# A change to a kernel

A Trainium2 kernel in Tile. Each change is traced through the code before it is run; then its result is given, and at the end why.

## The inputs

From the reference program:

~~~python
D_MODEL = 2048
BATCH = 1
SEQ = 256
DEPTH = 2
EPS = 1e-6
F32 = jnp.float32
N_GROUPS = 4
GROUP_WIDTH = D_MODEL // N_GROUPS
CHUNK = 64
GLA_HEADS = 4
GLA_DV = GROUP_WIDTH // GLA_HEADS
GLA_DK = GLA_DV // 2
GLA_GATE_RANK = 16
GLA_GATE_NORMALIZER = 16.0
RET_HEADS = 4
RET_DK = GROUP_WIDTH // RET_HEADS
RET_DV = GROUP_WIDTH // RET_HEADS
RET_ROT_BASE = 10000.0
SWA_Q_HEADS = 8
SWA_KV_HEADS = 2
SWA_HD = GROUP_WIDTH // SWA_Q_HEADS
WINDOW = 128
ROPE_THETA = 500000.0
ROPE_DIM = SWA_HD // 4
HG_HEADS = 4
HG_EXPAND = GROUP_WIDTH // HG_HEADS
HG_DV = GROUP_WIDTH // HG_HEADS
D_FF = ((8 * D_MODEL + 3 * 256 - 1) // (3 * 256)) * 256
IN_WIDTH = sum(IN_SPLITS)
kernel_name = "hymba_style_gla_ret_swa_hgrn2_adaln"
_drawn_inputs = setup_inputs
def setup_inputs(seed: int = 0) -> dict:
    key = jax.random.key(seed)
    ks = jax.random.split(key, 20)
    def nrm(k, shape, scale):
        return jax.random.normal(k, shape, F32) * scale
    return {
        "x": nrm(ks[0], (BATCH, SEQ, D_MODEL), 1.0),
        "c": nrm(ks[1], (BATCH, D_MODEL), 1.0),
        "positions": jnp.broadcast_to(jnp.arange(SEQ, dtype=jnp.int32), (BATCH, SEQ)),
        "w_ada": nrm(ks[2], (DEPTH, D_MODEL, 6 * D_MODEL), 0.5 * D_MODEL ** -0.5),
        "b_ada": nrm(ks[3], (DEPTH, 6 * D_MODEL), 0.02),
        "norm1_w": 1.0 + nrm(ks[4], (DEPTH, D_MODEL), 0.02),
        "w_in": nrm(ks[5], (DEPTH, D_MODEL, IN_WIDTH), D_MODEL ** -0.5),
        "gla_gate_w2": nrm(ks[6], (DEPTH, GLA_GATE_RANK, GLA_HEADS * GLA_DK), GLA_GATE_RANK ** -0.5),
        "gla_gate_b2": nrm(ks[7], (DEPTH, GLA_HEADS * GLA_DK), 0.1),
        "gla_norm_w": 1.0 + nrm(ks[8], (DEPTH, GLA_DV), 0.02),
        "swa_sinks": nrm(ks[9], (DEPTH, SWA_Q_HEADS), 0.5),
        "hgrn_lb": nrm(ks[10], (DEPTH, HG_HEADS * HG_EXPAND), 1.0),
        "hgrn_norm_w": 1.0 + nrm(ks[11], (DEPTH, HG_DV), 0.02),
        "w_out": nrm(ks[12], (DEPTH, D_MODEL, D_MODEL), D_MODEL ** -0.5),
        "norm2_w": 1.0 + nrm(ks[13], (DEPTH, D_MODEL), 0.02),
        "w_ffn_in": nrm(ks[14], (DEPTH, D_MODEL, 2 * D_FF), D_MODEL ** -0.5),
        "w_ffn_down": nrm(ks[15], (DEPTH, D_FF, D_MODEL), D_FF ** -0.5),
        "final_norm_w": 1.0 + nrm(ks[16], (D_MODEL,), 0.02),
    }
def setup_inputs(seed=0):
    import zlib
    import numpy as np
    out = dict(_drawn_inputs(seed))
    spreads = {}
    factors = {'norm1_w': 5.935,
     'gla_gate_b2': 8.0,
     'gla_norm_w': 8.0,
     'swa_sinks': 64.0,
     'hgrn_lb': 7.325,
     'hgrn_norm_w': 8.0,
     'norm2_w': 6.787,
     'final_norm_w': 8.41}
    for name, (base, spread) in spreads.items():
        noise = np.random.default_rng([zlib.crc32(name.encode()), seed]).standard_normal(out[name].shape)
        drawn = base * np.exp(spread * noise) if base else spread * noise
        out[name] = __import__('jax').numpy.asarray(drawn.astype(out[name].dtype))
    for name, factor in factors.items():
        out[name] = (out[name] * factor).astype(out[name].dtype)
    return out
~~~

## The kernel

This version passes the check below. Parts that the changes do not touch are left out, as marked.

~~~python
import math
from collections import deque
from contextlib import ExitStack
import numpy as np
import concourse.bass as bass
import concourse.tile as tile
from concourse import mybir
from concourse._compat import with_exitstack
F32 = mybir.dt.float32
F32R = mybir.dt.float32r
I32 = mybir.dt.int32
U8 = mybir.dt.uint8
AF = mybir.ActivationFunctionType
ALU = mybir.AluOpType
AX = mybir.AxisListType
P = 128
S = 256
NT = 2
D = 2048
KT = D // P
L = 2
W_IN = 6416
DFF = 5632
NFC = DFF // 512
EPS = 1e-6
HGC = 128.0 ** -0.5
TWO_PI = 2.0 * math.pi
MAGIC = 12582912.0
C1 = 6.28125
# ... lines 30 to 37 stand in the diff
    CF[_n] = (_o, _o + _w)
# ... lines 39 to 46 stand in the diff
    cf[:, CF["ident"][0]:CF["ident"][1]] = np.eye(P)
    i = np.arange(S)
    dd = np.zeros((P, 4, S))
    for h in range(4):
        lg = math.log1p(-(2.0 ** (-5 - h)))
        rel = i[None, :] - j[:, None]
        dd[:, h] = np.where(rel >= 0, np.exp(lg * np.maximum(rel, 0)), 0.0) * 128.0 ** -0.5
# ... lines 54 to 63 left out
    for lv in range(7):
        B = 1 << lv
# ... lines 66 to 70 left out
def decoder(ctx: ExitStack, tc: tile.TileContext, x_d, c_d, pos_d, w_ada, b_ada, n1_d, w_in, w2_d, b2_d,
# ... lines 72 to 75 left out
    con = ctx.enter_context(tc.tile_pool(name="con", bufs=1))
    big = ctx.enter_context(tc.tile_pool(name="big", bufs=NBIG))
    rawp = ctx.enter_context(tc.tile_pool(name="rawp", bufs=NRAW))
    hlp = ctx.enter_context(tc.tile_pool(name="hlp", bufs=LA + 1))
# ... lines 80 to 82 left out
    mps = ctx.enter_context(tc.tile_pool(name="mps", bufs=4, space=PS))
# ... lines 84 to 87 left out
    def T4(shape, dt=F32, n="t"):
        return big.tile(shape, dt, tag="T", name=nm(n))
    def T2(shape, dt=F32, n="u"):
        return two.tile(shape, dt, tag="U", name=nm(n))
    def SM(shape, n="s"):
        return sm.tile(shape, F32, tag="s%d" % int(np.prod(shape[1:])), name=nm(n))
    def MB(shape, n="m"):
        return mps.tile(shape, F32, tag="m", name=nm(n))
# ... lines 96 to 148 stand in the diff
        V.tensor_tensor(out=m, in0=c0, in1=c1, op=ALU.max)
        e = SM([P, 2, 4])
# ... lines 151 to 156 stand in the diff
        V.tensor_tensor(out=e, in0=e, in1=s.unsqueeze(1).to_broadcast([P, 2, 4]), op=ALU.mult)
        V.tensor_tensor(out=lbt[:, 0], in0=e[:, 0], in1=e[:, 0], op=ALU.subtract)
        V.tensor_tensor(out=lbt[:, 1], in0=e[:, 0], in1=e[:, 1], op=ALU.add)
        V.tensor_tensor(out=lbt[:, 1], in0=lbt[:, 1], in1=e[:, 0], op=ALU.subtract)
        V.tensor_scalar(out=omt, in0=lbt, scalar1=-1.0, scalar2=1.0, op0=ALU.mult, op1=ALU.add)
    cosr = con.tile([P, NT, 64], F32, name="cosr")
    sinr = con.tile([P, NT, 64], F32, name="sinr")
    nsinr = con.tile([P, NT, 64], F32, name="nsinr")
    coss = con.tile([P, NT, 8], F32, name="coss")
    sins = con.tile([P, NT, 8], F32, name="sins")
    nsins = con.tile([P, NT, 8], F32, name="nsins")
# ... lines 168 to 173 stand in the diff
            for t in range(NT):
                V.tensor_scalar(out=ang[:, t], in0=f, scalar1=pf[:, t:t + 1], scalar2=None, op0=ALU.mult)
            kk = T2([P, NT, n], n="kk")
            V.tensor_scalar(out=kk, in0=ang, scalar1=1.0 / TWO_PI, scalar2=MAGIC, op0=ALU.mult, op1=ALU.add)
            V.tensor_scalar(out=kk, in0=kk, scalar1=-MAGIC, scalar2=None, op0=ALU.add)
# ... lines 179 to 188 stand in the diff
    total = [0.0]
    def plan_block(W, r0, c0, w):
        plan.append((W, r0, c0, w))
        where[W.offset, W.shape, r0, c0] = total[0]
        total[0] += w / 256.0
    cur = [None]
    def split(src, hi, lo, act=False):
        if act:
            A.activation(hi, src, AF.Copy)
        else:
            V.tensor_copy(hi, src)
        V.tensor_tensor(out=lo, in0=src, in1=hi.bitcast(F32), op=ALU.subtract)
    def prepare():
        if cur[0] is None:
            cur[0] = [plan.popleft(), 0]
        (W, r0, c0, w), i = cur[0]
        key = (W.offset, r0, c0, w)
        raw = rawp.tile([P, 2, w], F32, tag="raw", name=nm("raw"))
        nc.sync.dma_start(raw, W[r0 + 2 * i * P:r0 + 2 * (i + 1) * P, c0:c0 + w].rearrange("(k p) n -> p k n", p=P))
        hi = hlp.tile([P, 2, w], F32R, tag="whi", name=nm("whi"))
        lo = hlp.tile([P, 2, w], F32R, tag="wlo", name=nm("wlo"))
        split(raw, hi, lo, act=True)
        ready.append((key, i, hi, lo))
        cur[0] = None if i else [cur[0][0], 1]
# ... lines 213 to 220 stand in the diff
    bg = deque()
    pos = [0.0, 0.0]
    quiet = [False]
    urgent = deque()
    mixq = deque()
    later = []
    done = set()
    def require(*key):
        while key not in done:
            if later:
                later.pop(0)[2]()
            else:
                bg.popleft()[1]()
    def flush_bg():
        while bg:
            bg.popleft()[1]()
        while later:
            later.pop(0)[2]()
    def flush_urgent():
        while urgent:
            urgent.popleft()()
# ... lines 242 to 269 left out
    def block(hi4, lo4, W, r0, c0, w, ps, first, last):
        for i in range(2):
            wh, wl = next_piece(W, r0, c0, w, i)
            for kk in range(2):
                k = 2 * i + kk
                st, sp = first and k == 0, last and k == 3
                for t in range(NT):
                    xh = hi4[:, k, t * P:(t + 1) * P]
                    xl = lo4[:, k, t * P:(t + 1) * P]
                    o = ps[t][:, :w]
                    TE.matmul(o, xh, wh[:, kk], start=st, stop=False)
                    TE.matmul(o, xh, wl[:, kk], start=False, stop=False)
                    TE.matmul(o, xl, wh[:, kk], start=False, stop=sp)
# ... lines 283 to 288 stand in the diff
            for kk in range(2):
                k = 2 * i + kk
                st, sp = first and k == 0, last and k == 3
                for f in range(4):
                    o = ps[f // 2][:, (f % 2) * S:(f % 2 + 1) * S]
                    a = wh[:, kk, f * P:(f + 1) * P]
                    b = wl[:, kk, f * P:(f + 1) * P]
# ... lines 296 to 301 left out
    def ada(l, c0, pair, on_pool, finish, defer, dl):
        st = {}
        w = 512 if pair else 1024
        np_ = 1024 // w
        def unit(k):
# ... lines 307 to 312 left out
            raw = rawp.tile([P, np_, w], F32, tag="raw", name=nm("raw"))
            rows_ = w_ada[l, k * P:(k + 1) * P, :]
            if pair:
                src = rows_[:, c0 - c0 % D:c0 - c0 % D + 2 * D]
                nc.sync.dma_start(raw, src.rearrange("p (j n) -> p j n", j=2)[:, :, c0 % D:c0 % D + w])
            else:
                nc.sync.dma_start(raw[:, 0], rows_[:, c0:c0 + w])
            ck = cond[:, k:k + 1]
            if k == 0:
                V.tensor_scalar(out=st["a"], in0=raw, scalar1=ck, scalar2=None, op0=ALU.mult)
# ... lines 323 to 333 stand in the diff
        for k in range(KT):
            bg.append((dl, lambda k=k: unit(k)))
    def ada_pair(l, which, g, on_pool, dl, defer=6):
        base = 0 if which == 1 else 6144
        sv, av = colv[l, "s%d" % which], colv[l, "a%d" % which]
        r = ROWS["n1" if which == 1 else "n2"] + 16 * l
        def fin(acc, accb):
            if defer:
# ... lines 342 to 354 stand in the diff
            V.scalar_tensor_tensor(out=av[:, c], in0=ps[:, 1], scalar=1.0, in1=cols[:, r + 4 * g:r + 4 * g + 4],
                                   op0=ALU.add, op1=ALU.mult)
        ada(l, base + 512 * g, True, on_pool, fin, defer, dl)
    gates = {}
# ... lines 359 to 396 stand in the diff
            for k2 in range(2):
                ps = MB([P, 2, S])
                for kk in range(2):
                    for t in range(NT):
# ... lines 401 to 410 stand in the diff
                    k = c * 4 + 2 * k2 + kk
                    A.activation(h[:, kk], pss[k2][:, kk], AF.Identity, scale=av[:, k:k + 1], bias=sv[:, k:k + 1])
# ... lines 413 to 418 stand in the diff
        for h in range(4):
            TE.transpose(ps[:, h], y[:, h * P:(h + 1) * P], ident)
        return lambda: split(ps, mt[0][:, :, t * P:(t + 1) * P], mt[1][:, :, t * P:(t + 1) * P], act=True)
    def head_norm(o, gs, mt, t):
        sq = T2([P, 512], n="sq")
        ss = SM([P, 4])
        for h in range(4):
            A.activation(sq[:, h * P:(h + 1) * P], o[:, h * P:(h + 1) * P], AF.Square, accum_out=ss[:, h:h + 1])
        A.activation(ss, ss, AF.Sqrt, scale=1.0 / P, bias=eps)
# ... lines 428 to 455 left out
    def gated(qT, kT, Pf, nft, v, gs, mt, work):
        hpf = 4 // nft
        F = nft * S
        Sx, kds, At = work
# ... lines 460 to 470 left out
        pss = []
# ... lines 472 to 488 left out
        for lv in range(7):
            B = 1 << lv
            kd = kds[(lv + 1) % 2]
            pl, pr = halves(p2, B)
# ... lines 493 to 530 left out
            def prev(ps=ps, lv=lv, B=B):
                al, ar = halves(At.rearrange("p h t i -> p (h t i)"), B)
# ... lines 533 to 538 left out
        V.tensor_tensor(out=qd, in0=qT[:, :, P:2 * P], in1=Pf[:, :, P:2 * P], op=ALU.mult)
# ... lines 540 to 550 left out
        ps = MB([P, 4, P])
# ... lines 552 to 555 left out
        yield
        def o_of(t):
            o = MB([P, 512], n="o")
            for hd in range(4):
                cs = slice(hd * P, (hd + 1) * P)
                if t == 1:
                    TE.matmul(o[:, cs], Ax[:, hd], v[:, 0, cs], start=True, stop=False)
# ... lines 563 to 570 stand in the diff
        G.memset(Sx, 1.0)
        return Sx, kds, T4([P, 4, NT, P], n="A")
    def gate_evac(ps, gs, l, which, n0, n):
        def one(t):
            A.activation(gs[:, t, n0:n0 + n], ps[t][:, 0:n], AF.Silu)
            if which is not None:
                g = gs[:, t, n0:n0 + n].rearrange("p (h d) -> p h d", d=P)
# ... lines 578 to 581 left out
    def copy_evac(ps, v, n0=0, n=512):
        for t in range(NT):
            urgent.append(lambda t=t: A.activation(v[:, t], ps[t][:, n0:n0 + n], AF.Copy))
    def start_mix(make):
        urgent.append(lambda: mixq.append(make()))
    def chunk(act, W, c0, w, ps):
        for g in range(4):
            block(act[0][g], act[1][g], W, g * 512, c0, w, ps, g == 0, g == 3)
        flush_urgent()
    def mixed_tiles():
# ... lines 592 to 598 stand in the diff
                TE.transpose(rT_ps[:, t * P:(t + 1) * P], r0[:, t], ident)
            rT = con.tile([16, S], F32, tag="rT", name=nm("rT"))
            A.activation(rT, rT_ps, AF.Copy)
            yield
            z = MB([P, 2, S])
# ... lines 604 to 610 stand in the diff
            A.activation(Pf, zz, AF.Abs)
# ... lines 612 to 618 stand in the diff
            yield
            yield from gated(qT, kT, Pf, 2, v, gs, mt, work)
        return mix
    def gla(act, l):
        W = w_in[l]
        ps = [DB() for _ in range(2)]
# ... lines 625 to 634 left out
        gs = T4([P, NT, 512], n="gg")
# ... lines 636 to 640 left out
        r0 = SM([P, NT, 16], n="r0")
# ... lines 642 to 647 left out
    def rotate(ps, co, si, ns, nh, half, dst, width):
        src = ps.rearrange("p (h d) -> p h d", d=width)
        n = 2 * half
        tmp = T2([P, nh, n], n="rt")
        V.tensor_tensor(out=tmp[:, :, 0:half], in0=src[:, :, half:n], in1=ns.unsqueeze(1).to_broadcast([P, nh, half]),
                        op=ALU.mult)
        V.tensor_tensor(out=tmp[:, :, half:n], in0=src[:, :, 0:half], in1=si.unsqueeze(1).to_broadcast([P, nh, half]),
                        op=ALU.mult)
# ... lines 656 to 658 left out
        G.tensor_tensor(out=dst[:, :, 0:n], in0=dst[:, :, 0:n], in1=tmp, op=ALU.add)
    def transposed(dst, src_of):
        pss = []
# ... lines 662 to 670 left out
    def retn(act, l):
        W = w_in[l]
        rot = []
        for c0 in (1552, 2064):
# ... lines 675 to 693 left out
        gs = T4([P, NT, 512], n="rg")
        gate_evac(psg, gs, l, None, 0, 512)
        mt = mixed_tiles()
        def mix():
# ... lines 698 to 701 left out
            pss = []
# ... lines 703 to 726 left out
    def swa(act, l):
        W = w_in[l]
        ps = [DB() for _ in range(NT)]
# ... lines 730 to 751 left out
        def mix():
# ... lines 753 to 757 left out
            for t in range(NT):
# ... lines 759 to 762 left out
                def at(h):
                    return sc[h // hpt][:, h % hpt]
# ... lines 765 to 802 left out
                def pv(b, pT):
# ... lines 804 to 832 left out
    def add_x(ps, t, c, sq, key):
        cs = slice(c * 512, (c + 1) * 512)
        tmp = T2([P, 512], n="tmp")
        gt = gates[key + (c // 2,)][:, (c % 2) * 512:(c % 2 + 1) * 512]
        V.tensor_tensor(out=tmp, in0=ps, in1=gt, op=ALU.mult)
        V.tensor_tensor(out=xt[t][:, cs], in0=xt[t][:, cs], in1=tmp, op=ALU.add)
        if sq:
            ssq_part(t, c)
        if fnw:
            x_c = xt[t][:, cs]
            V.tensor_tensor(out=x_c, in0=x_c, in1=fnw[c // 2][:, (c % 2) * 512:(c % 2 + 1) * 512], op=ALU.mult)
    fnw = []
    colv = {}
    for l in range(L):
# ... lines 847 to 853 stand in the diff
        if l == 0:
            for g in range(4):
                for c0, w in FIRST:
# ... lines 857 to 863 stand in the diff
                    plan_block(w_in[l], g * 512, c0, w)
        for c0, w in ((3600, 512), (4112, 256),
                      (1552, 512), (2064, 512), (2576, 512), (3088, 512)):
            for g in range(4):
                plan_block(w_in[l], g * 512, c0, w)
        for cp in range(2):
# ... lines 870 to 874 left out
        for f0, n in PIECES:
# ... lines 876 to 900 left out
    def hg_tiles():
        return T4([P, 4, S], n="hq"), T4([P, 4, S], n="hf"), T4([P, 4, S], n="hk"), T4([P, NT, 512], n="hv")
    def hgrn(act, nsteps, l):
        W = w_in[l]
        pq = [DB() for _ in range(2)]
        pf = [DB() for _ in range(2)]
# ... lines 907 to 915 stand in the diff
            if g == 3:
                for i in range(2):
                    urgent.append(lambda i=i: ev_q(i))
            block_T(hi, lo, W, g * 512, 4880, pf, g == 0, g == 3)
# ... lines 920 to 927 stand in the diff
        work = gated_work(4)
        pg = [DB() for _ in range(NT)]
        chunk(act, W, 5904, 512, pg)
        gs = T4([P, NT, 512], n="hg")
        gate_evac(pg, gs, l, 1, 0, 512)
        mt = mixed_tiles()
        start_mix(lambda: gated(qT, kT, Pf, 4, v, gs, mt, work))
        return mt
    def first_groups(act, nsteps, l, per_group):
        W = w_in[l]
        pq = [DB() for _ in range(2)]
        pf = [DB() for _ in range(2)]
        qT, Pf, kT, v = hg_tiles()
        ev_q, ev_f, ev_k = tail_hg(l, pq, pf, qT, Pf, kT)
        gs = T4([P, NT, 512], n="hg")
        qk = T4([P, 4, S], n="gqk")
        av = T4([P, NT, 512], n="gv")
        ag = T4([P, NT, 512], n="gg")
        r0 = SM([P, NT, 16], n="r0")
        def add_to(dst, ps, g, post=None):
# ... lines 948 to 955 left out
        def gated_silu(which, n):
            def f(d):
                A.activation(d, d, AF.Silu)
                d3 = d.rearrange("p (h d) -> p h d", d=P)
                G.tensor_tensor(out=d3, in0=d3, in1=nwb[:, l, which, :].unsqueeze(1).to_broadcast([P, n // P, P]),
                                op=ALU.mult)
            return f
# ... lines 963 to 970 stand in the diff
                for i in range(2):
                    urgent.append(lambda i=i: ev_q(i))
            block_T(hi, lo, W, g * 512, 4880, pf, g == 0, g == 3)
# ... lines 974 to 980 stand in the diff
                if c0 == 0:
                    block_T(hi, lo, W, g * 512, c0, ps, True, True)
                else:
                    block(hi, lo, W, g * 512, c0, w, ps, True, True)
                for t in range(NT):
                    d, post = {5392: (v[:, t], None), 5904: (gs[:, t], gated_silu(1, 512)),
                               0: (qk[:, 2 * t:2 * t + 2], None if t else scale_q), 512: (av[:, t], None),
                               1024: (ag[:, t, 0:256], gated_silu(0, 256)), 1280: (ag[:, t, 256:512], gated_silu(0, 256))}[c0]
                    src = ps[t][:, 0:min(w, 512)]
                    if c0 == 0:
                        src = src.rearrange("p (f t) -> p f t", f=2)
                    if c0 == 1280:
                        src = ps[t][:, 0:256]
                        urgent.append(lambda t=t, ps=ps, g=g: add_to(r0[:, t], ps[t][:, 256:272], g))
                    urgent.append(lambda d=d, src=src, g=g, post=post: add_to(d, src, g, post))
                if g == 3 and c0 == 5392:
                    for i in range(2):
                        urgent.append(lambda i=i: ev_k(i))
                if g == 3 and c0 == 0:
                    start_mix(lambda: gated(qT, kT, Pf, 4, v, gs, mtg, work))
            flush_urgent()
        start_mix(gla_mix(l, r0, qk[:, 0:2], qk[:, 2:4], av, ag, mta))
        return mtg, mta
    ODD = tuple(range(1, 13, 2))
    HALF = tuple(range(1, KT, 2))
# ... lines 1006 to 1043 stand in the diff
        m1 = retn(act, l)
        flush_urgent()
        mts = {3: m3, 0: m0, 1: m1, 2: m2}
        for cp in range(2):
            pss = []
            for ci in range(2):
                c = cp * 2 + ci
                while len(urgent) > 2 - 2 * ci:
# ... lines 1052 to 1057 stand in the diff
            if cp == 0:
                drain()
# ... lines 1060 to 1079 stand in the diff
                pg = [DB() for _ in range(NT)]
                pu = [DB() for _ in range(NT)]
                sg = []
                def silu(pg=pg, sg=sg):
                    for t in range(NT):
                        s_ = T2([P, 512], n="sg")
# ... lines 1086 to 1101 stand in the diff
                    silu()
                    chunk(act, w_fi[l], DFF + c * 512, 512, pu)
                hi = T4([P, 4, S], F32R, n="ah")
                lo = T4([P, 4, S], F32R, n="al")
                def act_steps(pu=pu, sg=sg, hi=hi, lo=lo):
                    V.tensor_tensor(out=sg[0], in0=pu[0], in1=sg[0], op=ALU.mult)
                    yield
# ... lines 1109 to 1115 left out
                st = act_steps()
# ... lines 1117 to 1120 left out
            if f0 == 0:
                for h in range(2):
                    require("g", l, 2, h)
            if l == L - 1 and f0 == 8:
                for h in range(2):
                    ft = T4([P, 1024], n="fnw")
                    nc.scalar.dma_start(ft, fnw_d[h * 1024:(h + 1) * 1024].rearrange("(o n) -> o n", o=1).to_broadcast([P, 1024]))
# ... lines 1128 to 1152 stand in the diff
    import concourse.bacc as bacc
    from concourse.bass_utils import run_bass_kernel_spmd
    nc = bacc.Bacc("TRN2", target_bir_lowering=False, num_devices=1)
    cf = const_tables()
    arrays, args = {}, []
    for name in _INS:
# ... lines 1159 to 1161 left out
        args.append(nc.dram_tensor(n, a.shape, mybir.dt.from_np(a.dtype), kind="ExternalInput").ap())
# ... lines 1163 to 1167 left out
~~~

## The check

Each version is built for the chip and then run in the instruction-level simulator with its race detector on. The run must end, and the outputs must be finite and agree with the reference within bounds. A version can fail by a data race, a semaphore race, a deadlock, NaN or inf, wrong values, a read of memory that it has not written, or a refusal by the build. The simulator fills memory that was never written with NaN and refuses most reads of bytes that still belong to an earlier tile. Tile gives a tile its slot at its first write; tiles of one tag take their slots in the order in which the code first writes them, while other ready work may be reordered; a deadlock over slots is found when the kernel is built. The race detector takes semaphore waits and drains, with what follows from them, as order. Queue order serves between TensorE's matmuls and transposes, except in the row-tile case below; on another engine it does not order a compute instruction's write after an earlier compute instruction's read, whatever the distance. It also counts as data races, when nothing orders them, two engines on one PSUM bank and 32-partition quadrant, reads included; two matmuls from different row tiles of one tiling mode into one bank and quadrant; and two Pool instructions in which different Q7 cores both read or both write the same 16 partitions, the cores being counted from each operand's start partition. A wait on an engine's compute instruction covers its earlier compute instructions. Most reads of SBUF or PSUM bytes last written under another tensor's name are refused, padding included.

## Change 1, to the kernel above

~~~diff
--- before.py
+++ after.py
@@ -30,8 +30,19 @@
 C2 = 2029.0 / 1048576.0
 C3 = TWO_PI - C1 - C2
 LA = 3
-NRAW = 7
-NBIG = 26
+NRAW = 10
+NBIG = 23
+DL = 18
+DG = 14
+FP = 2
+SETUP0 = 1
+XP = 0
+NPRE = 0
+DS = 1
+T1 = (0, 1, 0)
+F1 = 3
+F2 = 3
+QO = 1
 CF = {}
 _o = 0
 for _n, _w in (("swam", 256), ("ifr", 64), ("ifs", 8), ("D", 1024), ("lvm", 448), ("ident", 128)):
@@ -39,8 +50,8 @@
     _o += _w
 CF_W = _o
 CF_K = CF["D"][0]
-ROWS = {"c": 0, "n1": 16, "n2": 48, "lb": 80, "b2": 88}
-NROWS = 92
+ROWS = {"n1": 0, "n2": 32, "lb": 64, "b2": 72}
+NROWS = 76
 def const_tables():
     cf = np.zeros((P, CF_W), np.float32)
     j = np.arange(P)
@@ -96,53 +107,57 @@
     def DB(n="d"):
         return dps.tile([P, 512], F32, tag="d", name=nm(n))
     V, A, G, TE = nc.vector, nc.scalar, nc.gpsimd, nc.tensor
-    rows = con.tile([NROWS, P], F32, name="rows")
-    nc.scalar.dma_start(rows[0:16], c_d[0].rearrange("(r p) -> r p", p=P))
+    rowc = con.tile([KT, P], F32, name="rowc")
+    nc.scalar.dma_start(rowc, c_d[0].rearrange("(r p) -> r p", p=P))
     identt = con.tile([P, P], F32, name="identt")
     nc.scalar.dma_start(identt, cf_d[:, CF["ident"][0]:CF["ident"][1]])
     ident = identt[:, :]
-    nc.scalar.dma_start(rows[16:48], n1_d.rearrange("l (r p) -> (l r) p", p=P))
-    nc.scalar.dma_start(rows[48:80], n2_d.rearrange("l (r p) -> (l r) p", p=P))
-    nc.scalar.dma_start(rows[80:88], lb_d.rearrange("l (r p) -> (l r) p", p=P))
-    nc.scalar.dma_start(rows[88:92], b2_d.rearrange("l (r p) -> (l r) p", p=P))
+    rows = con.tile([NROWS, P], F32, name="rows")
+    def load_rows(q, src, n):
+        r = src.rearrange("l (r p) -> (l r) p", p=P)
+        q.dma_start(rows[ROWS[n]:ROWS[n] + r.shape[0]], r)
+    load_rows(nc.scalar, lb_d, "lb")
+    load_rows(nc.scalar, n1_d, "n1")
     cf = con.tile([P, CF_K], F32, name="cf")
     cm = con.tile([P, 7, 64], U8, name="cm")
     swam = cf[:, CF["swam"][0]:CF["swam"][1]]
     xt = []
     for t in range(NT):
         x_t = con.tile([P, D], F32, name=f"x{t}")
-        nc.scalar.dma_start(x_t, x_d[0, t * P:(t + 1) * P, :])
         xt.append(x_t)
     posi = con.tile([P, NT], I32, name="posi")
     nwb = con.tile([P, L, 2, P], F32, name="nwb")
     sinks = con.tile([P, L, 8], F32, name="sinks")
     w2 = con.tile([16, L, S], F32, name="w2")
     def late_consts():
-        nc.sync.dma_start(cf, cf_d[:, 0:CF_K])
         lvm = T4([P, 448], n="lvm")
         nc.sync.dma_start(lvm, cf_d[:, CF["lvm"][0]:CF["lvm"][1]])
         G.tensor_copy(cm.rearrange("p l n -> p (l n)"), lvm)
-        nc.sync.dma_start(posi, pos_d[0].rearrange("(t p) -> p t", p=P))
         nc.sync.dma_start(w2, w2_d.rearrange("l r c -> r l c"))
         for l in range(L):
             nc.sync.dma_start(nwb[:, l, 0, :], gnw_d[l:l + 1, :].to_broadcast([P, P]))
             nc.sync.dma_start(nwb[:, l, 1, :], hnw_d[l:l + 1, :].to_broadcast([P, P]))
             nc.sync.dma_start(sinks[:, l, :], sink_d[l:l + 1, :].to_broadcast([P, 8]))
-    ones = con.tile([P, P], F32, name="ones")
+    ones = con.tile([P, 1], F32, name="ones")
     V.memset(ones, 1.0)
+    ones_r = con.tile([P, P], F32R, name="ones_r")
+    V.tensor_copy(ones_r, ones.to_broadcast([P, P]))
     eps = con.tile([P, 1], F32, name="eps")
+    junk1 = con.tile([P, 1], F32, name="junk1")
     V.memset(eps, EPS)
     hpi = con.tile([P, 1], F32, name="hpi")
     V.memset(hpi, math.pi / 2)
-    cols_ps = MB([P, NROWS])
-    TE.transpose(cols_ps, rows, ident[:NROWS, :NROWS])
+    cond_ps = MB([P, KT])
+    TE.transpose(cond_ps, rowc, ident[:KT, :KT])
+    cond = con.tile([P, KT], F32, name="cond")
+    A.activation(cond, cond_ps, AF.Silu)
     cols = con.tile([P, NROWS], F32, name="cols")
-    V.tensor_copy(cols, cols_ps)
-    cond = con.tile([P, KT], F32, name="cond")
-    A.activation(cond, cols_ps[:, 0:16], AF.Silu)
     lbt = con.tile([P, L, 4], F32, name="lbt")
     omt = con.tile([P, L, 4], F32, name="omt")
     def lower_bounds():
+        cols_ps = MB([P, NROWS])
+        TE.transpose(cols_ps, rows, ident[:NROWS, :NROWS])
+        V.tensor_copy(cols, cols_ps)
         c0 = cols[:, ROWS["lb"]:ROWS["lb"] + 4]
         c1 = cols[:, ROWS["lb"] + 4:ROWS["lb"] + 8]
         m = SM([P, 4])
@@ -151,6 +166,7 @@
         V.tensor_tensor(out=e[:, 0], in0=c0, in1=m, op=ALU.subtract)
         V.tensor_tensor(out=e[:, 1], in0=c1, in1=m, op=ALU.subtract)
         A.activation(e, e, AF.Exp)
+        yield
         s = SM([P, 4])
         V.tensor_tensor(out=s, in0=e[:, 0], in1=e[:, 1], op=ALU.add)
         V.reciprocal(s, s)
@@ -168,6 +184,7 @@
     def trig():
         pf = SM([P, NT])
         V.tensor_copy(pf, posi)
+        sets = []
         for n, fr, co, si, ns in ((64, "ifr", cosr, sinr, nsinr), (8, "ifs", coss, sins, nsins)):
             f = cf[:, CF[fr][0]:CF[fr][1]]
             ang = T2([P, NT, n], n="ang")
@@ -179,10 +196,15 @@
             for cc in (C1, C2, C3):
                 V.scalar_tensor_tensor(out=ang, in0=kk, scalar=-cc, in1=ang, op0=ALU.mult, op1=ALU.add)
             V.tensor_scalar(out=ang, in0=ang, scalar1=-3.1415925, scalar2=3.1415925, op0=ALU.max, op1=ALU.min)
+            sets.append((ang, kk, co, si, ns))
+            yield
+        for ang, kk, co, si, ns in sets:
             A.activation(si, ang, AF.Sin)
-            V.tensor_scalar(out=ns, in0=si, scalar1=-1.0, scalar2=None, op0=ALU.mult)
             A.activation(kk, ang, AF.Abs)
             A.activation(co, kk, AF.Sin, scale=-1.0, bias=hpi)
+        yield
+        for _, _, _, si, ns in sets:
+            V.tensor_scalar(out=ns, in0=si, scalar1=-1.0, scalar2=None, op0=ALU.mult)
     plan = deque()
     ready = deque()
     where = {}
@@ -213,8 +235,8 @@
     def fill(n=LA):
         while len(ready) < n and (plan or cur[0] is not None):
             prepare()
-    def next_piece(W, r0, c0, w, i):
-        fill(1 if quiet[0] else LA)
+    def next_piece(W, r0, c0, w, i, n=LA):
+        fill(n)
         key, j, hi, lo = ready.popleft()
         assert key == (W.offset, r0, c0, w) and i == j, (key, j, r0, c0, w, i)
         return hi, lo
@@ -283,6 +305,25 @@
                 if kk == 0:
                     half()
             pump(w / 512.0)
+    def blocks_by_token(bs, after):
+        pcs = [[next_piece(W, r0, c0, w, i, 1) for i in range(2)] for _, _, W, r0, c0, w, _, _, _ in bs]
+        for t in range(NT):
+            for b, (hi4, lo4, W, r0, c0, w, ps, first, last) in enumerate(bs):
+                o = ps[t][:, :w]
+                for k in range(4):
+                    wh, wl = pcs[b][k // 2]
+                    xh = hi4[:, k, t * P:(t + 1) * P]
+                    xl = lo4[:, k, t * P:(t + 1) * P]
+                    TE.matmul(o, xh, wh[:, k % 2], start=first and k == 0, stop=False)
+                    TE.matmul(o, xh, wl[:, k % 2], start=False, stop=False)
+                    TE.matmul(o, xl, wh[:, k % 2], start=False, stop=last and k == 3)
+                    if k < 3 and (t, b, k) in after:
+                        after[t, b, k]()
+                if (t, b) in after:
+                    after[t, b]()
+        pos[0] += 2 * len(bs)
+        for e in later:
+            e[0] -= 2 * len(bs)
     def block_T(hi4, lo4, W, r0, c0, ps, first, last):
         for i in range(2):
             wh, wl = next_piece(W, r0, c0, 512, i)
@@ -323,11 +364,13 @@
             elif k not in on_pool:
                 V.scalar_tensor_tensor(out=st["a"], in0=raw, scalar=ck, in1=st["a"], op0=ALU.mult, op1=ALU.add)
             else:
-                pr = T4([P, np_, w], n="prod")
-                A.activation(pr, raw, AF.Copy, scale=ck)
-                G.tensor_tensor(out=st["b"], in0=st["b"], in1=pr, op=ALU.add)
+                A.activation(raw, raw, AF.Copy, scale=ck)
+                G.tensor_tensor(out=st["b"], in0=st["b"], in1=raw, op=ALU.add)
             if k == KT - 1:
-                if defer:
+                if defer is None:
+                    fill(FP)
+                    finish(st["a"], st["b"])
+                elif defer:
                     later.append([defer, None, lambda: finish(st["a"], st["b"])])
                 else:
                     finish(st["a"], st["b"])
@@ -342,13 +385,14 @@
                 G.tensor_tensor(out=acc, in0=acc, in1=accb, op=ALU.add)
                 later.append([3, ("c", l, which, g), lambda: reduce_(acc)])
             else:
-                V.tensor_tensor(out=acc, in0=acc, in1=accb, op=ALU.add)
-                reduce_(acc)
-        def reduce_(acc):
+                reduce_(accb, acc)
+        def reduce_(*parts):
             ps = MB([P, 2, 4])
-            for j in range(2):
-                for f in range(4):
-                    TE.matmul(ps[:, j, f:f + 1], acc[:, j, f * P:(f + 1) * P], ones[:, 0:1], start=True, stop=True)
+            for i, a in enumerate(parts):
+                for j in range(2):
+                    for f in range(4):
+                        TE.matmul(ps[:, j, f:f + 1], a[:, j, f * P:(f + 1) * P], ones,
+                                  start=i + j + f == 0, stop=i == len(parts) - 1 and j + f == 4, skip_group_check=True)
             done.add(("c", l, which, g))
             c = slice(4 * g, 4 * g + 4)
             V.tensor_copy(sv[:, c], ps[:, 0])
@@ -359,38 +403,59 @@
     def ada_gate(l, which, h, on_pool, dl):
         def fin(acc, accb):
             G.tensor_tensor(out=acc, in0=acc, in1=accb, op=ALU.add)
+            hls = []
+            def parts():
+                for j in range(2):
+                    ah, al = T2([P, 512], F32R, n="ah"), T2([P, 512], F32R, n="al")
+                    split(acc[:, 0, j * 512:(j + 1) * 512], ah, al, act=True)
+                    hls.append((ah, al))
             def bcast():
                 gt = T4([P, 1024], n="gate")
                 for j in range(2):
                     ps = MB([P, 512])
-                    TE.matmul(ps, ones, acc[:, 0, j * 512:(j + 1) * 512], start=True, stop=True)
+                    TE.matmul(ps, ones_r, hls[j][0], start=True, stop=False)
+                    TE.matmul(ps, ones_r, hls[j][1], start=False, stop=True)
                     A.activation(gt[:, j * 512:(j + 1) * 512], ps, AF.Copy)
                 gates[l, which, h] = gt
                 done.add(("g", l, which, h))
+            later.append([2, None, parts])
             later.append([3, ("g", l, which, h), bcast])
         ada(l, (4096 if which == 1 else 10240) + h * 1024, False, on_pool, fin, 6, dl)
     ssq = con.tile([P, NT, 4], F32, name="ssq")
     def ssq_part(t, c):
         junk = T2([P, 512], n="junk")
         A.activation(junk, xt[t][:, c * 512:(c + 1) * 512], AF.Square, accum_out=ssq[:, t, c:c + 1])
-    def get_rstd():
-        s = SM([P, NT], n="rstd")
-        V.tensor_reduce(s, ssq, AX.X, ALU.add)
+    rstd = {}
+    def get_rstd(t):
+        s = SM([P, 1], n="rstd")
+        V.tensor_reduce(s, ssq[:, t], AX.X, ALU.add)
         A.activation(s, s, AF.Sqrt, scale=1.0 / D, bias=eps)
         V.reciprocal(s, s)
-        return s
-    def norm_steps(av, sv, his, los):
-        rstd = get_rstd()
-        def scaled(c):
-            xs = []
+        rstd[t] = s
+    def scaled(c, t):
+        x_s = T2([P, 512], n="xs")
+        V.tensor_scalar(out=x_s, in0=xt[t][:, c * 512:(c + 1) * 512], scalar1=rstd[t], scalar2=None, op0=ALU.mult)
+        return x_s
+    def norm_first(t):
+        get_rstd(t)
+        return scaled(0, t)
+    def norm_steps(av, sv, his, los, xs, by_token=True):
+        if by_token:
+            hi = T4([P, 4, S], F32R, n="hTh")
+            lo = T4([P, 4, S], F32R, n="hTl")
+            his.append(hi)
+            los.append(lo)
             for t in range(NT):
-                x_s = T2([P, 512], n="xs")
-                V.tensor_scalar(out=x_s, in0=xt[t][:, c * 512:(c + 1) * 512], scalar1=rstd[:, t:t + 1], scalar2=None,
-                                op0=ALU.mult)
-                xs.append(x_s)
-            return xs
-        xs = scaled(0)
-        for c in range(4):
+                ps = MB([P, 4, P])
+                for k in range(4):
+                    TE.transpose(ps[:, k], xs[t][:, k * P:(k + 1) * P], ident)
+                h = T2([P, 4, P], n="h")
+                for k in range(4):
+                    A.activation(h[:, k], ps[:, k], AF.Identity, scale=av[:, k:k + 1], bias=sv[:, k:k + 1])
+                split(h, hi[:, :, t * P:(t + 1) * P], lo[:, :, t * P:(t + 1) * P])
+                yield
+            xs = [scaled(1, t) for t in range(NT)]
+        for c in range(1 if by_token else 0, 4):
             hi = T4([P, 4, S], F32R, n="hTh")
             lo = T4([P, 4, S], F32R, n="hTl")
             pss = []
@@ -401,10 +466,8 @@
                         q = (2 * k2 + kk) * P
                         TE.transpose(ps[:, kk, t * P:(t + 1) * P], xs[t][:, q:q + P], ident)
                 pss.append(ps)
-            if c < 3:
-                xs = scaled(c + 1)
-            if c == 0:
-                fill()
+            if 0 < c < 3:
+                xs = [scaled(c + 1, t) for t in range(NT)]
             for k2 in range(2):
                 h = T2([P, 2, S], n="h")
                 for kk in range(2):
@@ -413,6 +476,9 @@
                 split(h, hi[:, 2 * k2:2 * k2 + 2], lo[:, 2 * k2:2 * k2 + 2])
             his.append(hi)
             los.append(lo)
+            if c == 0:
+                fill()
+                xs = [scaled(c + 1, t) for t in range(NT)]
             yield
     def to_mixed(y, mt, t):
         ps = MB([P, 4, P])
@@ -563,8 +629,8 @@
                 TE.matmul(o[:, cs], At[:, hd, t], v[:, t, cs], start=t == 0, stop=True)
             return o
         yield from finish_heads(o_of, gs, mt)
-    def gated_work(nft):
-        Sx = T4([P, nft * S], n="Sx")
+    def gated_work(nft, Sx=None):
+        Sx = T4([P, nft * S], n="Sx") if Sx is None else Sx
         kds = [T4([P, 4, S], n="kd") for _ in range(2)]
         for kd in kds:
             G.memset(kd, 0.0)
@@ -592,7 +658,9 @@
         return T4([P, 4, S], F32R, n="mh"), T4([P, 4, S], F32R, n="ml")
     def gla_mix(l, r0, qT, kT, v, gs, mt):
         def mix():
-            work = gated_work(2)
+            both = T4([P, 2, 2, S], n="gs")
+            Pf = both[:, 1]
+            work = gated_work(2, both[:, 0].rearrange("p f t -> p (f t)"))
             yield
             rT_ps = MB([16, S])
             for t in range(NT):
@@ -604,7 +672,6 @@
             for f in range(2):
                 TE.matmul(z[:, f], w2[:, l, f * P:(f + 1) * P], rT, start=True, stop=True)
             zz = T2([P, 2, S], n="zz")
-            Pf = T4([P, 2, S], n="gf")
             for f in range(2):
                 b = cols[:, ROWS["b2"] + 2 * l + f:ROWS["b2"] + 2 * l + f + 1]
                 A.activation(zz[:, f], z[:, f], AF.Identity, bias=b)
@@ -612,7 +679,7 @@
             yield
             A.activation(Pf, Pf, AF.Exp, scale=-1.0)
             yield
-            A.activation(Pf, Pf, AF.Ln, bias=ones[:, 0:1])
+            A.activation(Pf, Pf, AF.Ln, bias=ones)
             yield
             V.scalar_tensor_tensor(out=Pf, in0=zz, scalar=0.0, in1=Pf, op0=ALU.min, op1=ALU.subtract)
             A.activation(Pf, Pf, AF.Exp, scale=1.0 / 16.0)
@@ -847,7 +914,7 @@
         for wh in ("s1", "a1", "s2", "a2"):
             colv[l, wh] = con.tile([P, KT], F32, name=f"{wh}_{l}")
     FIRST = ((4368, 512), (4880, 512), (5392, 512), (5904, 512), (0, 512), (512, 512), (1024, 256), (1280, 272))
-    HG = ((4368, True), (4880, True), (5392, False))
+    HG = (5392, 4368, 4880)
     WO = ((3, 1536), (0, 0), (2, 1024), (1, 512))
     PIECES = ((0, 4), (4, 4), (8, 3))
     for l in range(L):
@@ -857,7 +924,7 @@
                     plan_block(w_in[l], g * 512, c0, w)
         else:
             for g in range(4):
-                for c0, _ in HG:
+                for c0 in HG:
                     plan_block(w_in[l], g * 512, c0, 512)
             for c0, w in FIRST[3:]:
                 for g in range(4):
@@ -907,9 +974,14 @@
         pv = [MB([P, 512]) for _ in range(2)]
         qT, Pf, kT, v = hg_tiles()
         ev_q, ev_f, ev_k = tail_hg(l, pq, pf, qT, Pf, kT)
-        next(nsteps)
         for g in range(4):
+            if g:
+                block(act[0][g], act[1][g], W, g * 512, 5392, 512, pv, False, g == 3)
+            else:
+                blocks_by_token([(act[0][0], act[1][0], W, 0, 5392, 512, pv, True, False)],
+                                {(0, 0): lambda: next(nsteps), (1, 0): fill})
             if g < 3:
+                require("c", l, 1, g + 1)
                 next(nsteps)
             hi, lo = act[0][g], act[1][g]
             block_T(hi, lo, W, g * 512, 4368, pq, g == 0, g == 3)
@@ -920,8 +992,6 @@
             if g == 3:
                 for i in range(2):
                     urgent.append(lambda i=i: ev_f(i))
-            block(hi, lo, W, g * 512, 5392, 512, pv, g == 0, g == 3)
-        flush_urgent()
         for i in range(2):
             urgent.append(lambda i=i: ev_k(i))
         copy_evac(pv, v)
@@ -963,8 +1033,14 @@
         work = gated_work(4)
         mtg, mta = mixed_tiles(), mixed_tiles()
         for g in range(4):
-            per_group(g)
-            next(nsteps)
+            if g == 0:
+                per_group(0)
+                next(nsteps)
+                for _ in range(XP):
+                    bg.popleft()[1]()
+            elif NPRE == 0:
+                per_group(g)
+                next(nsteps)
             hi, lo = act[0][g], act[1][g]
             block_T(hi, lo, W, g * 512, 4368, pq, g == 0, g == 3)
             if g == 3:
@@ -974,7 +1050,10 @@
             if g == 3:
                 for i in range(2):
                     urgent.append(lambda i=i: ev_f(i))
-            for c0, w in FIRST[2:]:
+            for i, (c0, w) in enumerate(FIRST[2:]):
+                if i == 6 - NPRE and g < 3:
+                    per_group(g + 1)
+                    next(nsteps)
                 while len(urgent) > 2:
                     urgent.popleft()()
                 ps = [MB([P, 512]) for _ in range(2)]
@@ -1006,38 +1085,85 @@
     def at(W, r0, c0):
         return where[W.offset, W.shape, r0, c0]
     for g in range(4):
-        ada_pair(0, 1, g, ODD, at(w_in[0], g * 512, 4368) - 1, 0)
+        ada_pair(0, 1, g, ODD, at(w_in[0], g * 512, 4368) - DS, 0 if g else None)
     for l in range(L):
         if l:
             for g in range(4):
-                ada_pair(l, 1, g, HALF, at(w_in[l], max(g - 1, 0) * 512, 4368) - 12)
+                ada_pair(l, 1, g, HALF, at(w_in[l], max(g - 1, 0) * 512, 5392) - (12 if g else DL))
         for h in range(2):
             ada_gate(l, 1, h, HALF, at(w_out[l], WO[3][1], 0) - 10)
         for g in range(4):
-            ada_pair(l, 2, g, HALF, at(w_fi[l], max(g - 1, 0) * 512, 0) - 10)
+            ada_pair(l, 2, g, HALF, at(w_fi[l], max(g - 1, 0) * 512, 0) - (DG if g else DL))
         for h in range(2):
             ada_gate(l, 2, h, HALF, at(w_fd[l], 0, 0) - 6)
-    for _ in range(8):
+    def setup():
+        yield from lower_bounds()
+        yield
+        for t in range(NT):
+            for c in range(4):
+                ssq_part(t, c)
+            yield
+        for t in range(NT):
+            xs.append(norm_first(t))
+        yield
+        yield from trig()
+    his, los, xs = [], [], []
+    prep = setup()
+    for k in range(KT):
         bg.popleft()[1]()
-    for t in range(NT):
+        if k == 0:
+            load_rows(nc.gpsimd, n2_d, "n2")
+            load_rows(nc.gpsimd, b2_d, "b2")
+            nc.gpsimd.dma_start(posi, pos_d[0].rearrange("(t p) -> p t", p=P))
+            nc.gpsimd.dma_start(cf, cf_d[:, 0:CF_K])
+        if k < NT:
+            nc.sync.dma_start(xt[k], x_d[0, k * P:(k + 1) * P, :])
+        if k >= SETUP0:
+            next(prep, None)
+    nsteps = norm_steps(colv[0, "a1"], colv[0, "s1"], his, los, xs, False)
+    def last_blocks(bs, adds, key, nsteps, xs):
+        def added(t, b):
+            if t == 0 and b == 0:
+                flush_urgent()
+            if t and b == 0 and nsteps is not None:
+                fill(1)
+            for ps, c, bb in adds:
+                if bb == b:
+                    add_x(ps[t], t, c, t == 0 or b > 0, key)
+                elif t and bb < b:
+                    ssq_part(t, c)
+            if b == len(bs) - 1:
+                if xs is None:
+                    get_rstd(t)
+                    put_out(t)
+                else:
+                    if t:
+                        fill(F2)
+                    xs.append(norm_first(t))
+        after = {(t, b): lambda t=t, b=b: added(t, b) for t in range(NT) for b in range(len(bs))}
+        if nsteps is not None:
+            def first():
+                next(nsteps)
+                fill(F1)
+            after[1, 1, 1] = first
+        blocks_by_token(bs, after)
+    def put_out(t):
         for c in range(4):
-            ssq_part(t, c)
-    lower_bounds()
+            y = xt[t][:, c * 512:(c + 1) * 512]
+            if c % 2:
+                A.activation(y, y, AF.Copy, scale=rstd[t])
+            else:
+                V.tensor_scalar(out=y, in0=y, scalar1=rstd[t], scalar2=None, op0=ALU.mult)
+            nc.sync.dma_start(out_d[0, t * P:(t + 1) * P, c * 512:(c + 1) * 512], y)
     for l in range(L):
-        his, los = [], []
         act = (his, los)
-        nsteps = norm_steps(colv[l, "a1"], colv[l, "s1"], his, los)
         if l == 0:
             def per_group(g):
                 require("c", 0, 1, g)
                 if g == 1:
                     late_consts()
-                if g == 2:
-                    trig()
             m3, m0 = first_groups(act, nsteps, l, per_group)
         else:
-            for g in range(4):
-                require("c", l, 1, g)
             m3 = hgrn(act, nsteps, l)
             m0 = gla(act, l)
         m2 = swa(act, l)
@@ -1052,6 +1178,10 @@
                     urgent.popleft()()
                 pss.append([DB() for _ in range(NT)])
                 for i, (gi, r) in enumerate(WO[:3]):
+                    if cp == 1 and ci == 1:
+                        quiet[0] = quiet[0] or i >= QO
+                        if i == 0:
+                            A.activation(junk1, eps, AF.Sqrt)
                     if cp == 0 and ci == 0 and gi == 2:
                         drain(1)
                     block(mts[gi][0], mts[gi][1], w_out[l], r, c * 512, 512, pss[ci], i == 0, False)
@@ -1060,20 +1190,21 @@
                 flush_urgent()
                 require("g", l, 1, 0)
                 require("g", l, 1, 1)
-            for ci in range(2):
-                c = cp * 2 + ci
-                if c == 3:
-                    quiet[0] = True
-                gi, r = WO[3]
-                block(mts[gi][0], mts[gi][1], w_out[l], r, c * 512, 512, pss[ci], False, True)
-                for t in range(NT):
-                    urgent.append(lambda t=t, c=c, p=pss[ci]: add_x(p[t], t, c, True, (l, 1)))
-        flush_urgent()
-        quiet[0] = False
-        his, los = [], []
-        act = (his, los)
-        quiet[0] = False
-        nsteps = norm_steps(colv[l, "a2"], colv[l, "s2"], his, los)
+            gi, r = WO[3]
+            bs = [(mts[gi][0], mts[gi][1], w_out[l], r, (cp * 2 + ci) * 512, 512, pss[ci], False, True)
+                  for ci in range(2)]
+            if cp:
+                quiet[0] = False
+                require("c", l, 2, 0)
+                his, los, xs = [], [], []
+                act = (his, los)
+                nsteps = norm_steps(colv[l, "a2"], colv[l, "s2"], his, los, xs)
+                last_blocks(bs, [(pss[0], 2, 0), (pss[1], 3, 1)], (l, 1), nsteps, xs)
+            else:
+                for ci in range(2):
+                    block(*bs[ci])
+                    for t in range(NT):
+                        urgent.append(lambda t=t, c=ci, p=pss[ci]: add_x(p[t], t, c, True, (l, 1)))
         for f0, npc in PIECES:
             ah, al = [], []
             for c in range(f0, f0 + npc):
@@ -1086,16 +1217,19 @@
                         A.activation(s_, pg[t], AF.Silu)
                         sg.append(s_)
                 if c == 0:
-                    require("c", l, 2, 0)
-                    next(nsteps)
-                    for g in range(4):
+                    def next_group(l=l):
+                        require("c", l, 2, 1)
+                        next(nsteps)
+                    blocks_by_token([(his[0], los[0], w_fi[l], 0, b, 512, ps, True, False) for b, ps in ((0, pg), (DFF, pu))],
+                                    {T1: lambda: next(nsteps), (0, 1): next_group, (1, 0): lambda: fill(2), (1, 1): fill})
+                    for g in range(1, 4):
                         if g < 3:
                             require("c", l, 2, g + 1)
                             next(nsteps)
-                        block(his[g], los[g], w_fi[l], g * 512, 0, 512, pg, g == 0, g == 3)
+                        block(his[g], los[g], w_fi[l], g * 512, 0, 512, pg, False, g == 3)
                         if g == 3:
                             silu()
-                        block(his[g], los[g], w_fi[l], g * 512, DFF, 512, pu, g == 0, g == 3)
+                        block(his[g], los[g], w_fi[l], g * 512, DFF, 512, pu, False, g == 3)
                     flush_urgent()
                 else:
                     chunk(act, w_fi[l], c * 512, 512, pg)
@@ -1128,25 +1262,29 @@
                     fnw.append(ft)
             for c in range(4):
                 ps = [DB() for _ in range(NT)]
-                for i in range(npc):
-                    if c == 3 and f0 == 8 and i == 2:
-                        quiet[0] = True
-                    block(ah[i], al[i], w_fd[l], (f0 + i) * 512, c * 512, 512, ps, i == 0, i == npc - 1)
+                bs = [(ah[i], al[i], w_fd[l], (f0 + i) * 512, c * 512, 512, ps, i == 0, i == npc - 1)
+                      for i in range(npc)]
+                if c == 2 and f0 == 8:
+                    A.activation(junk1, eps, AF.Sqrt)
+                if c == 3 and f0 == 8:
+                    if l < L - 1:
+                        require("c", l + 1, 1, 0)
+                        his, los, xs = [], [], []
+                        nsteps = norm_steps(colv[l + 1, "a1"], colv[l + 1, "s1"], his, los, xs)
+                    else:
+                        nsteps = xs = None
+                        flush_bg()
+                    quiet[0] = True
+                    for b in bs[:-2]:
+                        block(*b)
+                    quiet[0] = False
+                    last_blocks(bs[-2:], [(ps, 3, 1)], (l, 2), nsteps, xs)
+                    continue
+                for b in bs:
+                    block(*b)
                 flush_urgent()
                 for t in range(NT):
                     urgent.append(lambda t=t, c=c, ps=ps: add_x(ps[t], t, c, f0 == 8, (l, 2)))
-        flush_urgent()
-        quiet[0] = False
-    flush_bg()
-    rstd = get_rstd()
-    for c in range(4):
-        for t in range(NT):
-            y = xt[t][:, c * 512:(c + 1) * 512]
-            if t:
-                A.activation(y, y, AF.Copy, scale=rstd[:, t:t + 1])
-            else:
-                V.tensor_scalar(out=y, in0=y, scalar1=rstd[:, t:t + 1], scalar2=None, op0=ALU.mult)
-            nc.sync.dma_start(out_d[0, t * P:(t + 1) * P, c * 512:(c + 1) * 512], y)
 _INS = ["x", "c", "positions", "w_ada", "b_ada", "norm1_w", "w_in", "gla_gate_w2", "gla_gate_b2", "gla_norm_w",
         "swa_sinks", "hgrn_lb", "hgrn_norm_w", "w_out", "norm2_w", "w_ffn_in", "w_ffn_down", "final_norm_w"]
 def kernel(**inputs):
~~~

### Trace

1. Inventory, in diff order.
- Constants: `NRAW` 7→10, `NBIG` 26→23, `ROWS` without "c", `NROWS` 76.
- Setup: `rowc`, `rows`, `load_rows`; `ones` shrinks to [P,1]; `ones_r` and `junk1` are new; `cond` comes from its own transpose; `cols` is filled inside `lower_bounds`.
- `lower_bounds` and `trig` become generators with yields.
- `next_piece` takes n; `blocks_by_token` is new.
- `ada`: product written in place in `raw`, `defer is None`; `reduce_` over two parts in one bank; gates through hi/lo in tag U.
- `get_rstd(t)`, `scaled`, `norm_first`, `norm_steps` by token.
- `gated_work` takes Sx; `gla_mix` shares one T tile.
- `HG` order, `hgrn`, `first_groups`, the start section, `last_blocks`, `put_out`, the w_out tail, first FFN block and last w_fd block.

2. Space. A raw tile is [P,2,512] fp32, 4096 B: +3 makes +12288 B. A T tile is [P,4,256] fp32, 4096 B: −3 makes −12288 B. In `con`: rowc +512, ones_r +512, ones about −508, cols −64, junk1 a few bytes. Growth is about half a KiB, plus perhaps a new small tag "s1". The full total cannot be formed, as the pool lines are left out.

3. Are all 76 rows written before the transpose? n1 gives rows 0..31, n2 32..63, lb 64..71, b2 [2,256] 72..75. lb and n1 are loaded at once; n2 and b2 are issued at k=0. `SETUP0` is 1, so `TE.transpose(cols_ps, rows, ...)` first appears at k=1. Fully covered. `cond` needs only `rowc` [16,128] and `ident[:16,:16]`.

4. Setup stepping: k=1 runs to Exp, k=2 ends the bounds, k=3 and k=4 do the squares of t=0 and 1, k=5 both `norm_first`, k=6 and 7 the two angle sets, k=8 Sin, k=9 the negations. x0 and x1 are issued at k=0,1, and posi and cf at k=0. Sixteen trips leave room. `finish` for group 0 comes in unit 15, after `cols` is written.

5. Does `reduce_` damage its own partial sums? Eight columns share one bank. `start=i + j + f == 0` is true only at the very first matmul, which writes 128 partitions and so clears the bits of the bank in all four quadrants. Columns 1..7 of part 0 find clear bits and overwrite; part 1 finds set bits and adds. The Trainium skill's PSUM page gives this as a working idiom for groups on disjoint columns. `j + f == 4` with i=1 is met only at j=1, f=3, the last matmul. Deferred calls pass one part, and the same counts hold.

6. Gates: `ones_r` is F32R, written by VectorE from a broadcast. `parts` writes ah/al (tag U, 2 KiB each), `bcast` reads them. `later` receives `parts` (2) before `bcast` (3), and `require` pops from the front, so `hls` is filled. Four U slots stay held between them; whether that starves a mixer depends on the pool size, a line that is left out. In place, `A.activation(raw, raw, ...)` is then read by Pool; Tile orders that cross-engine read and raw's release.

7. `norm_steps` counts. Layer 0: `by_token=False`, four yields, and four `next` calls in `first_groups`; `i == 6 - NPRE` never holds, since i ends at 5. The next chunk is scaled after c=0, then for c=1,2: each chunk has its xs. FFN: five yields (t0, t1, c1, c2, c3). Calls: `after[1,1,1]`, T1=(0,1,0), (0,1), g=1, g=2. That is five. The t=1 half of hi is written at T1, before the t=1 matmuls are emitted. `hgrn`: `after[1,1,1]`, (0,0), then g=0,1,2. Five again, and his[g] exists at each g.

8. Is xs[0] present at `after[1,1,1]`? It is appended in `added(0,1)`, before t=1 starts. xs[1] is appended in `added(1,1)`, before the second step.

9. Weight slots: `LA + 1` = 4 per tag. `blocks_by_token` with two blocks holds 4 pieces. With `n=1` and 3 ready, three are popped and one prepared: four held, none ready. At (1,0) two pieces have had their last matmul; `fill(1)` or `fill(2)` fits. At (1,1,1) the pieces of block 0 plus the first of block 1 are finished: three slots given back, one of them taken again by `fill(1)`, and `fill(F1)` wants two more. The next call's fourth waits for the last piece, whose matmuls are already emitted. Exactly sufficient, no cycle.

10. Piece order: the layer 1 plan now gives 5392, 4368, 4880 per g, and `hgrn` consumes them so. FFN: his[0] with columns 0, then DFF, then g=1.. alternating, as before. In w_out and w_fd each block takes both pieces in the old order. The assert on key holds.

11. Residual and squares. w_out tail: t=0 adds c=2 and c=3 with squares; t=1, b=0 adds without one; at b=1 `elif t and bb < b` supplies `ssq_part(1,2)`. All four columns of `ssq` are fresh before `get_rstd`. w_fd: c=2's adds are out of `urgent` by `added(0,0)`, c=3 at b=1 with squares before the fnw multiply. `put_out` then scales by rstd[t]. `flush_bg` has run by then.

12. PSUM in `hgrn`: the removed `flush_urgent()` leaves ev_f queued, with ev_k and copies behind it, while pg starts. pg needs two banks, which pq gives back after ev_q, queued before the 4880 block. pv holds two of four MB slots; a norm step from c=1 needs two more. That fits.

13. `both` is [P,2,2,256] fp32, 4096 B; Sx = both[:,0], Pf = both[:,1], disjoint, Sx memset and Pf written by the Abs activation before use. T slots at g=3 in `first_groups`: act 8, hg and GLA tiles 8, Sx, two kd, At 4: 20, plus two ada accumulators if those use tag T. 23 covers it; product tiles and a separate gf are gone, and mixed tiles are first written late. The margin is thin but no printed line exceeds it.

14. `A.activation(junk1, eps, AF.Sqrt)` has no reader. Hidden uses of a wide `ones` cannot be seen.

15. No fault follows from printed lines. Riskiest are the tighter T count and U slots held from `parts` to `bcast`, where a slot deadlock would be the failure. The riskiest new data access, the multi-column accumulation in `reduce_`, is closed by `start=i + j + f == 0`. The forecast is a pass.

Verdict before the run: it passes the check (chance of passing: 77 in 100).

### Result

The version deadlocked.

~~~text
DeadlockException: Deadlock detected!
Tile acc410_2255 (needed by I-2261, InstTensorScalarPtr from kernel.py::363) is waiting for a slot of tag 'T' of pool 'big' (bufs=23); all of that tag's slots are held by A64_317, Sx61_311, acc320_1738, accb321_1739, accb411_2256, gg59_309, gqk57_307, gv58_308, hTh161_834, hTh248_1324, hTh335_1813, hTh69_322, hTl162_835, hTl249_1325, hTl336_1814, hTl70_323, hf53_303, hg56_306, hk54_304, hq52_302, hv55_305, kd62_312, kd63_313.
Tile m414_2274 (needed by I-2282, InstMatmult from kernel.py::302) is waiting for a slot of tag 'm' of pool 'mps' (bufs=4); all of that tag's slots are held by m390_2156, m401_2211, m402_2212, m413_2263.
Tile raw445_2449 (needed by I-2450, InstDMACopy from kernel.py::229) is waiting for a slot of tag 'raw' of pool 'rawp' (bufs=10); all of that tag's slots are held by raw412_2259, raw416_2276, raw421_2304, raw427_2347, raw430_2365, raw432_2371, raw436_2402, raw438_2409, raw442_2439, raw443_2442.
If the tiles on a line above must be live at the same time, raise bufs= for their tag or give some of them another tag.
  line 1302, in kernel: with tile.TileContext(nc) as tc:
~~~

## Trying a fix

The first line of the message gives 23 holders of tag T: eight `hTh`/`hTl`, twelve tiles of `first_groups` (four from `hg_tiles`, `hg`, `gqk`, `gv`, `gg`, `Sx`, two `kd`, `A`), `acc320`, `accb321` and `accb411`. `acc410` needs a 24th. Two accumulator pairs overlap: `ada_gate` passes `defer` 6, so its `fin` waits in `later` while the next pair's first unit runs. By the name counts, the older pair is likely the first gate's. Step 13 counted one pair. `NBIG = 23` set the fault off; removing `prod` and the separate `gf` justifies at most two slots fewer than 26. The `m` and `raw` lines likely queue behind the blocked VectorE instruction. The repair must supply one T slot; taking its 4096 B from `NRAW` keeps the space total and the deferred finish.

~~~diff
--- before.py
+++ after.py
@@ -31,6 +31,6 @@
 C3 = TWO_PI - C1 - C2
 LA = 3
-NRAW = 10
-NBIG = 23
+NRAW = 9
+NBIG = 24
 DL = 18
 DG = 14
~~~

Twenty base tiles plus two pairs make 24, so `acc410` gets its slot. The first `fin` then frees `accb321`, `parts` frees `acc320`, and the gate tile takes one of these. Both tile kinds take 4096 B, so the total stays. Nine raw tiles still exceed the earlier seven, and each has its readers emitted right after its load. The remaining risk is a later T peak of 25, at the mixed tiles or a third pair, which this deadlock hid. Chance of passing: 80 in 100.

The patched version passed the check.

The run confirms that 24 `T` slots and nine `raw` slots suffice, though not on a chip, where the patched version was not run. For the check this cures the fault. It gives up one of the three added `raw` slots and restores one of the three slots cut from `T`. "justifies at most two slots fewer than 26" is not shown: no printed line bounds how many `prod` tiles were live. Neither constant was tested alone, and the reading of the left-out pacing stays a guess.

## Why change 1 failed

The rule, which the message states, is that a tile needing a slot stops the build when every slot of its tag is held and none can come free. Before the change, `NBIG = 26` gave room for both accumulator pairs beside the twenty other tiles, and for `prod` tiles besides. `parts` still reads `acc` after `fin`, while `bg` puts the next gate's units directly behind.

On a chip. The build stops while the instructions are being ordered, so no program exists and nothing reaches a chip.

The trace in hindsight. Step 13 went wrong. It wrote "plus two ada accumulators if those use tag T. 23 covers it", assuming that only one ada is live at a time.

The printed code argues against it. `later.append([defer, None, lambda: finish(st["a"], st["b"])])` keeps both accumulators past unit 15, and nothing there holds back the next job in `bg`. Against a cut of three slots, that overlap had to be counted.

Step 15 named "the tighter T count" as a risk, but rested on step 13's sum. Its other worry, the U slots held from `parts` to `bcast`, does not appear in the message, and the patched version keeps those lines. Step 2 checked only that the bytes balance, which says nothing about how many tiles are live.

To carry over. When a change lowers `bufs` of a shared tag, count the tiles live at the fullest point. Where a finish is deferred, include both the accumulators still waiting for it and those that the next queued job has already begun.
